# A change to a kernel

A Trainium2 kernel in Tile. Each change is traced through the code before it is run; then its result is given, and at the end why.

## The inputs

From the reference program:

~~~python
D_MODEL = 1024
BATCH = 1
SEQ = 256
DEPTH = 2
N_EVEN = (DEPTH + 1) // 2
N_ODD = DEPTH // 2
HEAD_DIM = 64
ATT_HEADS = D_MODEL // (2 * HEAD_DIM)
ATT_WIDTH = ATT_HEADS * HEAD_DIM
ROPE_DIM = HEAD_DIM // 4
ROPE_THETA = 500000.0
DILATED_BRANCHES = ((128, 1), (512, 4), (2048, 16))
ATT_BLOCK = 128
NEG_INF = -1e30
SSM_WIDTH = D_MODEL - ATT_WIDTH
SSM_GROUP = 16
SSM_GROUPS = SSM_WIDTH // SSM_GROUP
SSM_STATE = 64
EVEN_IN = 3 * ATT_WIDTH + SSM_WIDTH
LRU_WIDTH = D_MODEL
LRU_BLOCKS = 4
LRU_BLOCK_DIM = LRU_WIDTH // LRU_BLOCKS
CONV_WIDTH = 4
RG_C = 8.0
FFN_HIDDEN = -(-8 * D_MODEL // (3 * 256)) * 256
NORM_EPS = 1e-6
GRID_W = 64
ROPE_THETA_2 = 10000.0
Q_BLOCK = 128
EPS = 1e-6
N_MIXERS = 2
N_MEM = 256
MEM_HEADS = 4
MEM_HEAD_DIM = 128
MEM_W = MEM_HEADS * MEM_HEAD_DIM
MLA_HEADS = 8
MLA_Q_RANK = 384
MLA_KV_RANK = 256
MLA_NOPE = 128
MLA_ROPE = 64
MLA_V = 128
MLA_IN_W = MLA_Q_RANK + MLA_KV_RANK + MLA_ROPE
GQA_HEADS = 8
GQA_KV_HEADS = 2
GQA_HEAD_DIM = 128
def setup_inputs(seed=0):
    out = dict(first_inputs(seed))
    for name, value in second_inputs(seed + 1).items():
        if name != "x":
            out[name + "_2"] = value
    return out
def setup_inputs(seed=0):
    import zlib
    import numpy as np
    out = dict(_drawn_inputs(seed))
    spreads = {}
    factors = {'s5_a_re': 8.0,
     'rg_conv_b': 2.902,
     'rg_b_r': 8.0,
     'rg_b_i': 8.0,
     'mem_norm_2': 8.0,
     'norm_mix_2': 6.133,
     'memq_norm_2': 8.0,
     'memk_norm_2': 8.0,
     'mla_q_a_norm_2': 8.0,
     'mla_kv_a_norm_2': 8.0,
     'mla_q_norm_2': 8.0,
     'mla_k_norm_2': 8.0,
     'gqa_q_norm_2': 8.0,
     'gqa_k_norm_2': 8.0}
    for name, (base, spread) in spreads.items():
        noise = np.random.default_rng([zlib.crc32(name.encode()), seed]).standard_normal(out[name].shape)
        drawn = base * np.exp(spread * noise) if base else spread * noise
        out[name] = __import__('jax').numpy.asarray(drawn.astype(out[name].dtype))
    for name, factor in factors.items():
        out[name] = (out[name] * factor).astype(out[name].dtype)
    return out
~~~

## The kernel

This version passes the check below. Parts that the changes do not touch are left out, as marked.

~~~python
import math
from contextlib import ExitStack
import concourse.bass as bass
import concourse.tile as tile
from concourse import mybir
from concourse._compat import with_exitstack
from concourse.masks import make_identity
F32 = mybir.dt.float32
F32R = mybir.dt.float32r
I32 = mybir.dt.int32
AF = mybir.ActivationFunctionType
ALU = mybir.AluOpType
AX = mybir.AxisListType
PSUM = bass.MemoryType.PSUM
P = 128
D = 1024
KD = D // P
FF = 2816
EPS = 1e-6
HALVES = (0, 1)
# ... lines 21 to 81 left out
COLS = {}
def _layout_cols():
    at = 0
# ... lines 85 to 115 left out
class Net:
    def __init__(self, ctx, tc, ins, plan):
        self.tc, self.nc, self.ins, self.plan = tc, tc.nc, ins, plan
# ... lines 119 to 127 left out
        self.const = e(tc.tile_pool(name="const", bufs=1))
# ... lines 129 to 148 left out
    def bank(self):
        return self.mm.tile([P, 512], F32, name=self.name("pm"), tag="pm")
    def tbank(self):
        return self.tr.tile([P, 512], F32, name=self.name("pt"), tag="pt")
    def junkt(self):
        return self.junk.tile([P, 512], F32, name=self.name("j"), tag="j")
    def col(self, name, i=0, n=1):
        at, _ = COLS[name]
# ... lines 157 to 159 left out
    def mul(self, out, a, b):
        return self.tt(out, a, b, ALU.mult)
    def add(self, out, a, b):
# ... lines 163 to 165 left out
    def ts(self, out, a, s1, op0, s2=None, op1=None):
        if op1 is None:
            return self.nc.vector.tensor_scalar(out=out, in0=a, scalar1=s1, scalar2=None, op0=op0)
        return self.nc.vector.tensor_scalar(out=out, in0=a, scalar1=s1, scalar2=s2, op0=op0, op1=op1)
    def stt(self, out, a, s, b, op0, op1):
        return self.nc.vector.scalar_tensor_tensor(out=out, in0=a, scalar=s, in1=b, op0=op0, op1=op1)
    def act(self, out, a, func=AF.Copy, **kw):
        if func == AF.Copy and not isinstance(kw.get("scale", 1.0), float):
            func = AF.Identity
        return self.nc.scalar.activation(out, a, func, **kw)
# ... lines 176 to 184 left out
    def later(self, delay, fn, writes=()):
        self.pending.append((self.pe_time + delay, fn, set(writes)))
# ... lines 187 to 194 left out
    def emit(self, items):
        was, self.running = self.running, True
        for _, fn, _ in items:
# ... lines 198 to 209 left out
    def raw_weights(self, specs):
        out = []
        i = 0
        while i < len(specs):
            group, n = [], 0
            while i < len(specs) and n + specs[i][3] - specs[i][2] <= 1024:
                w = specs[i][3] - specs[i][2]
                group.append((n, w, specs[i]))
# ... lines 218 to 220 left out
            src = self.ins["wall"][self.wall_at : self.wall_at + P * n]
            self.nc.sync.dma_start(out=raw[:, :n], in_=src.rearrange("(p f) -> p f", p=P))
            self.plan.append((self.wall_at, n, [g[2] for g in group]))
            self.wall_at += P * n
            out.append((raw, n, [g[:2] for g in group]))
        return out
    def weights(self, specs):
        out = []
        for raw, n, blocks in self.raw_weights(specs):
            hi = self.wsp.tile([P, 1024], F32R, name=self.name("wh"), tag="wh")
            lo = self.wsp.tile([P, 1024], F32R, name=self.name("wl"), tag="wl")
            self.relief += self.share
            if self.relief >= 1.0:
                self.relief -= 1.0
                self.nc.vector.tensor_copy(hi[:, :n], raw[:, :n])
            else:
                self.act(hi[:, :n], raw[:, :n])
            self.sub(lo[:, :n], raw[:, :n], hi[:, :n].bitcast(F32))
            out += [(hi[:, at : at + w], lo[:, at : at + w]) for at, w in blocks]
        return out
# ... lines 241 to 246 left out
    def group(self, X, h, ws, n, order=None):
        order = list(range(X.K)) if order is None else order
        ps = None
        for k in order:
            self.need((X, h, k))
            if ps is None:
                ps = self.bank()[:, :n]
            self.mm3(ps, X.span(h, k), ws[k], k == order[0], k == order[-1])
        return ps
    def by_weights(self, banks, X, k, ws):
# ... lines 257 to 259 left out
        for f in range(2 * len(banks)):
            o = banks[f // 2][:, (f % 2) * 256 : (f % 2 + 1) * 256]
            w = slice(f * P, (f + 1) * P)
# ... lines 263 to 266 left out
    def wide_t(self, X, mat, c0):
        banks = [self.bank() for _ in (0, 1)]
        for k in range(0, X.K, 4):
            ws = self.weights([(mat, i * P, c0, c0 + 256) for i in range(k, k + 4)])
            for i, (wh, wl) in enumerate(ws, k):
# ... lines 272 to 274 left out
                for f, b in enumerate(banks):
                    w = slice(f * P, (f + 1) * P)
# ... lines 277 to 280 left out
    def wide_sum(self, out, banks):
# ... lines 282 to 284 left out
        for f, b in enumerate(banks):
            self.add(out[:, f * 256 : (f + 1) * 256], b[:, 0:256], c[:, f * 256 : (f + 1) * 256])
    def linear_t(self, X, mat, c0, c1):
        banks = [self.bank() for _ in range((c1 - c0) // 256)]
        for k in range(0, X.K, 2):
            ws = self.weights([(mat, i * P, c0, c1) for i in (k, k + 1)])
            for i in (0, 1):
                self.by_weights(banks, X, k + i, ws[i])
        return banks
# ... lines 294 to 300 stand in the diff
            self.act(out[:, 0:256], ps[:, 0:256])
        self.later(TUNE["rows"], go, [("rows", out.name)])
        return out[:, 0:256], ("rows", out.name)
    def linear32(self, x, mat, c0, c1, sink):
        K = len(x[0])
        ps = [self.bank()[:, : c1 - c0] for h in HALVES]
        k = 0
        for raw, _, blocks in self.raw_weights([(mat, k * P, c0, c1) for k in range(K)]):
            for at, w in blocks:
                for h in HALVES:
                    self.mmul(ps[h], x[h][k], raw[:, at : at + w], k == 0, k == K - 1)
# ... lines 312 to 315 left out
    def linear(self, X, mat, c0, c1, sink, order=None, ahead=(), paired=False):
        order = list(range(X.K)) if order is None else order
        if paired:
            ps = [self.bank()[:, : c1 - c0] for _ in HALVES]
            for i in range(0, X.K, 2):
                ws = ahead[i : i + 2] or self.weights([(mat, k * P, c0, c1) for k in order[i : i + 2]])
# ... lines 322 to 328 left out
        ahead = list(ahead)
        ws = dict(zip(order, ahead + self.weights([(mat, k * P, c0, c1) for k in order[len(ahead) :]])))
        for h in HALVES:
            sink(h, self.group(X, h, ws, c1 - c0, order))
    def rsqrt(self, w, n, out=None):
        z = self.sm(n) if out is None else out
        self.nc.gpsimd.tensor_tensor(out=z, in0=w, in1=self.mhalf[:, 0:n], op=ALU.pow)
        return z
    def sumsq(self, src, width, scale=None):
        parts = []
        scale = math.sqrt(1.0 / width) if scale is None else scale
        for a in src:
            s = self.sm()
            self.act(self.junkt()[:, : a.shape[1]], a, AF.Square, scale=scale, accum_out=s)
            parts.append(s)
        w = self.sm()
        if len(parts) == 1:
            self.ts(w, parts[0], EPS, ALU.add)
        else:
            self.ts(w, parts[0], parts[1], ALU.add, EPS, ALU.add)
        return w
# ... lines 350 to 357 left out
    def transpose4(self, slices):
        pt = self.tbank()
        for i, a in enumerate(slices):
            self.transpose(pt[:, i * P : (i + 1) * P], a)
        return pt
    def parts(self, X, h, k, src, n, gains=None):
# ... lines 364 to 368 left out
        else:
            for i in range(n):
                self.act(hi[:, i], src[:, i], scale=gains[i])
                self.stt(lo[:, i], src[:, i], gains[i], hi[:, i].bitcast(F32), ALU.mult, ALU.subtract)
    def gains(self, name):
        return [self.col(name, i) for i in range(COLS[name][1])]
    def residual(self, X, h, ps, post, gains, last=False, f=None, mean=None):
        x = self.x[h]
        halfs = [x[:, 0:512], x[:, 512:1024]]
        if post is not None:
            w = self.sumsq(ps, D, mean)
            mg = []
            for c in (0, 1):
# ... lines 382 to 384 left out
                else:
                    self.stt(m, ps[c], f, post[c], ALU.mult, ALU.mult)
                mg.append(m)
            r = self.rsqrt(w, 1)
            delay = TUNE["resd"]
            for c in (0, 1):
                self.stt(halfs[c], mg[c], r, halfs[c], ALU.mult, ALU.add)
        else:
            delay = TUNE["resd2"]
            for c in (0, 1):
                if f is None:
                    self.add(halfs[c], ps[c], halfs[c])
                else:
                    self.stt(halfs[c], ps[c], f, halfs[c], ALU.mult, ALU.add)
                if last:
                    self.nc.sync.dma_start(out=self.ins["out"][h, :, c * 512 : (c + 1) * 512], in_=halfs[c])
# ... lines 401 to 403 left out
        return self.rsqrt(self.sumsq(halfs, D), 1)
# ... lines 405 to 411 left out
    def ffn(self, X, r, gate, up, g_at, u_at, down, post, gains, last=False, aside=None):
# ... lines 413 to 422 left out
        rows, key = self.spread_rows(r)
# ... lines 424 to 445 left out
    def rows_out(self, Y, mat, order, tail, gp, gains, last=False, r=(None, None), mean=(None, None)):
        acc = {}
        order = list(order)
        X, R = Operand(self, KD), [None, None]
        def tile(h, k, ws, cs=(0, 1)):
            self.need((Y, h, k))
            if h not in acc:
                acc[h] = [self.bank(), self.bank()]
            for c in cs:
                self.mm3(acc[h][c], Y.span(h, k), ws[c], k == order[0], k == order[-1])
# ... lines 456 to 482 left out
    def attention(self, jobs, Y):
        po = {}
        def finish(i, p3, job, norm):
            if i % 2 == 0:
                po[i] = self.bank()
            bank = po[i - i % 2]
# ... lines 489 to 491 left out
            pt = self.transpose4([p3[:, h, kt * P : (kt + 1) * P] for kt in (0, 1) for h in HALVES])
# ... lines 493 to 535 left out
    def heads_out(self, Y, k, src, scale=1.0):
        hi, lo = Y.both(k, 2)
        src = src.rearrange("p (k f) -> p k f", k=2)
        self.act(hi, src, scale=scale)
        if scale == 1.0:
            self.sub(lo, src, hi.bitcast(F32))
        else:
            self.stt(lo, src, scale, hi.bitcast(F32), ALU.mult, ALU.subtract)
    def head_sumsq(self, src, nh, dh, r=None):
        w = self.sm(nh)
        scale = math.sqrt(1.0 / dh)
        if r is not None:
            scale = self.sm()
            self.ts(scale, r, math.sqrt(1.0 / dh), ALU.mult)
        sq = self.junkt()
        if nh > 4:
            self.act(sq[:, : nh * dh], src, AF.Square, scale=scale)
            self.nc.vector.tensor_reduce(
                out=w, in_=sq[:, : nh * dh].rearrange("p (n d) -> p n d", n=nh), axis=AX.X, op=ALU.add
# ... lines 555 to 557 left out
        self.ts(w, w, EPS, ALU.add)
        return w
    def normed_heads(self, out, src, nh, dh, r, delay, then, writes):
        rs = self.rsqrt(self.head_sumsq(src, nh, dh, r), nh)
        def scaled():
            f = self.sm(nh)
            self.ts(f, rs, r, ALU.mult)
# ... lines 565 to 567 left out
    def memory_kv(self, i, split, X, between):
        R = self.mem_r
# ... lines 570 to 572 left out
        def k_sink(h, ps):
            ke = self.slot()
            def go():
                pt = self.transpose4([ke[:, n * P : (n + 1) * P] for n in range(4)])
                for j in (0, 1):
                    self.act(
                        KT[j].rearrange("p (n t) -> p n t", n=2)[:, :, h * P : (h + 1) * P],
                        pt[:, j * 256 : (j + 1) * 256].rearrange("p (n t) -> p n t", n=2),
                        scale=self.col(f"memk{i}"),
                    )
            self.normed_heads(ke, ps, 4, 128, R[h], TUNE["mkn"], lambda: self.later(TUNE["mkgo"], go, [("mem_kv", i)]), [("mem_kv", i)])
        def v_sink(h, ps):
            self.act(V[h], ps, scale=R[h])
        linear(X, f"w_mem_kv{i}", 0, 512, k_sink)
        if split:
            ahead = self.weights([(f"w_mem_kv{i}", k * P, 512, 1024) for k in range(4)])
            between()
            linear(X, f"w_mem_kv{i}", 512, 1024, v_sink, ahead=ahead)
# ... lines 591 to 594 left out
    def head_factors(self, src, r):
        sc = self.sm(4)
        self.ts(sc, self.rsqrt(self.head_sumsq(src, 4, 128, r), 4), r, ALU.mult, 128.0 ** -0.5, ALU.mult)
        return sc
    def q_mem_sink(self, i, r, state):
        state["q"], state["s"] = [None, None], [None, None]
        def sink(h, ps):
# ... lines 602 to 604 left out
            def go():
                pt = self.transpose4([qe[:, n * P : (n + 1) * P] for n in range(4)])
                qT = self.slot()
                self.act(qT, pt, scale=self.col(f"memq{i}"))
# ... lines 609 to 621 left out
    def axial(self, t, C, S, nh, dh):
        q = dh // 4
        tmp, out = self.slot(), self.slot()
# ... lines 625 to 628 left out
        for b in (0, 1):
            vv = t[:, :n].rearrange("p (m b c) -> p m b c", b=2, c=q)[:, :, 1 - b]
            oo = tmp[:, :n].rearrange("p (m b c) -> p m b c", b=2, c=q)[:, :, b]
# ... lines 632 to 638 left out
        self.add(out[:, :n], out[:, :n], tmp[:, :n])
        return out
    def first_operand(self, src, gain, step=0.0):
        X = Operand(self, KD)
        def go(h, g):
            t = self.slot()
            self.nc.sync.dma_start(out=t, in_=self.ins[src][h, :, g * 512 : (g + 1) * 512])
            self.parts(X, h, 4 * g, t, 4, self.gains(gain)[4 * g : 4 * g + 4])
        for h in HALVES:
            for g in (0, 1):
# ... lines 649 to 654 stand in the diff
        for h in HALVES:
            m = [self.slot() for _ in range(2)]
            X.append([m[k // 4][:, (k % 4) * P : (k % 4 + 1) * P] for k in range(KD)])
            for g in (0, 1):
                self.nc.sync.dma_start(out=m[g], in_=self.ins["memT"][h, :, g * 512 : (g + 1) * 512])
            for k in range(KD):
                self.act(X[h][k], X[h][k], scale=self.col("mem_norm", k))
        return X
    def memory_factors(self):
        for h in HALVES:
            rows = [self.slot() for _ in range(2)]
            for g in (0, 1):
                self.nc.sync.dma_start(out=rows[g], in_=self.ins["mem"][h, :, g * 512 : (g + 1) * 512])
            r = self.const.tile([P, 1], F32, name=f"mem_r{h}")
            self.mem_r.append(self.rsqrt(self.sumsq(rows, D), 1, r))
    def cst(self, n=16):
        return self.s5c.tile([P, n], F32, name=self.name("c"), tag=self.name("ct"))
    def s5_exps(self):
# ... lines 673 to 675 left out
        self.act(dt, self.col("log_dt", 0, 16), AF.Exp)
        self.mul(xr, a_re, dt)
        self.mul(th, a_im, dt)
        self.act(rho, xr, AF.Exp)
        self.act(rho4, xr, AF.Exp, scale=4.0)
        self.s5_base = th, rho, rho4
        self.lru_e = self.const.tile([P, 8], F32, name="lru_e")
        lam = self.col("lam", 0, 8)
        self.stt(self.lru_e, lam, -1.0, lam, ALU.mult, ALU.max)
        self.act(self.lru_e, self.lru_e, AF.Exp, scale=-1.0)
# ... lines 686 to 708 stand in the diff
        nc = self.nc
        cst = self.cst
        a_re, a_im = self.col("a_re", 0, 16), self.col("a_im", 0, 16)
        _, rho, rho4 = self.s5_base
        s1, c1, tmp = self.s5_turn
        def cmul(x, y, out=None):
            r, i = (cst(), cst()) if out is None else out
            self.mul(r, x[0], y[0])
            self.mul(tmp, x[1], y[1])
            self.sub(r, r, tmp)
            self.mul(i, x[0], y[1])
            self.mul(tmp, x[1], y[0])
            self.add(i, i, tmp)
# ... lines 722 to 731 left out
        self.ts(nr, a[0][0], 1.0, ALU.subtract)
        self.mul(den, a_re, a_re)
        self.mul(tmp, a_im, a_im)
        self.add(den, den, tmp)
        nc.vector.reciprocal(den, den)
        self.mul(fr, nr, a_re)
        self.mul(tmp, a[0][1], a_im)
        self.add(fr, fr, tmp)
        self.mul(fr, fr, den)
        self.mul(fi, a[0][1], a_re)
        self.mul(tmp, nr, a_im)
        self.sub(fi, fi, tmp)
        self.mul(fi, fi, den)
        sb, tb = self.s5_bc, self.big()
        self.ts(sb[:, 768:1024], sb[:, 768:1024], -1.0, ALU.mult)
# ... lines 747 to 763 left out
        self.add(bb[1], t1[:, 256:512], t2[:, 0:256])
# ... lines 765 to 773 left out
        def products(um, m, ts):
            w = [t[:, : 32 * m].rearrange("p (i b j) -> p i b j", i=2, b=16) for t in ts]
# ... lines 776 to 779 left out
        def sums(w, m):
            self.sub(self.E[:, :, m : 2 * m], w[0][:, 0], w[1][:, 1])
            self.add(self.F[:, :, m : 2 * m], w[0][:, 1], w[1][:, 0])
        um = [u4]
        def doubling():
            for m in (1, 2, 4, 8, 16):
# ... lines 786 to 791 left out
                yield
                sums(w, m)
                self.sub(rr, rr, ii)
                self.add(ri, ri, ri)
                um.append((rr, ri))
                yield
        steps = doubling()
        step = lambda: next(steps, None)
        down = [t[:, 0:48].rearrange("p (n b) -> p n b", b=16)[:, ::-1] for t in powers]
        for o, (f1, f2), op in ((cw_re, (0, 1), ALU.subtract), (cw_im, (1, 0), ALU.add)):
# ... lines 802 to 808 left out
        self.BA, self.CA = ([self.big(), self.big()] for _ in range(2))
# ... lines 810 to 815 left out
        for o, (x, y), op in ((cw_re, (c_re, c_im), ALU.add), (cw_im, (c_im, c_re), ALU.subtract)):
# ... lines 817 to 822 left out
        for _ in steps:
            pass
        sums(products(um[-1], 32, (t1, t2)), 32)
        for i, c in enumerate((c_re, c_im)):
            pad(C0[i], c, 1)
        def turn(i):
            for g in range(4):
                pt = self.transpose4([self.CA[i][:, n * P : (n + 1) * P] for n in range(4 * g, 4 * g + 4)])
                self.act(self.BA[i][:, g * 512 : (g + 1) * 512], pt)
            pad(self.CA[i], (cw_re, cw_im)[i], 4)
# ... lines 833 to 839 stand in the diff
            k4 = pk.rearrange("p (b r c) -> p b r c", b=4, r=4)
            for b in range(4):
                n = 4 * g + b
                for o, w in ((0, 32), (32, 96)):
                    for i in (0, 1):
                        rhs = C0[i][:, n * 32 : (n + 1) * 32] if o == 0 else self.CA[i][:, n * P : n * P + 96]
                        self.mmul(pk[:32, b * P + o : b * P + o + w], B0[i][:, n * 32 : (n + 1) * 32], rhs, i == 0, i == 1)
            self.add(k4[:32, :, 0], k4[:32, :, 0], dd[:32].rearrange("p (b c) -> p b c", b=16)[:, 4 * g : 4 * g + 4])
# ... lines 848 to 850 left out
    def s5_states(self, U2):
        H = [None, None]
        v = lambda t: t.rearrange("p (b j) -> p b j", b=8)
        def states(g):
            S = [self.bank(), self.bank()]
# ... lines 856 to 863 left out
            self.add(xr, xr, t)
# ... lines 865 to 868 left out
            for x in (xr, xi):
                y = self.slot()
                self.nc.vector.tensor_tensor_scan(out=y, data0=self.decay[g], data1=x, initial=0.0, op0=ALU.mult, op1=ALU.add)
                G.append(v(y)[:, :, 0:63])
# ... lines 873 to 884 left out
            self.add(o, o, t)
            H[g] = hr, hi
        return H, [lambda g=g: states(g) for g in (0, 1)]
    def s5_out(self, U2, H, Y, keys):
        ytm = [self.slot(), self.slot()]
        for g in (0, 1):
            ps = self.bank()
            for b in range(8):
                n = 8 * g + b
                o = ps[:, b * 64 : (b + 1) * 64]
                w, j = slice(n * P, (n + 1) * P), slice(b * 64, (b + 1) * 64)
                self.mmul(o, self.TO[:, w], U2[g][:, j], True, False)
# ... lines 897 to 906 left out
        def turn():
            for h in HALVES:
                pt = self.transpose4([ytm[h][:, k * P : (k + 1) * P] for k in range(4)])
                for g in (0, 1):
                    self.act(
                        yf[g].rearrange("p (k q) -> p k q", k=2)[:, :, h * P : (h + 1) * P],
                        pt[:, g * 256 : (g + 1) * 256].rearrange("p (k q) -> p k q", k=2),
# ... lines 914 to 917 left out
        def glu():
            ws = self.weights([("w_glu", k * P, 0, 512) for k in range(4)])
            for g in (0, 1):
                ps = self.bank()
                for m in (0, 1):
                    o = ps[:, m * 256 : (m + 1) * 256]
                    w = slice((2 * g + m) * P, (2 * g + m + 1) * P)
# ... lines 925 to 931 left out
                self.act(th, ps, AF.Tanh, scale=0.5)
                self.stt(th, th, 1.0, yf[g], ALU.add, ALU.mult)
                self.heads_out(Y, 4 + 2 * g, th, 0.5)
        self.later(TUNE["s5t"], turn, keys)
    def rope(self, h, t):
        v = t.rearrange("p (n d) -> p n d", n=8)
        a, b = v[:, :, 0:8], v[:, :, 8:16]
        cos = self.rcos[:, h * 8 : h * 8 + 8].unsqueeze(1).to_broadcast([P, 8, 8])
        sin = self.rsin[:, h * 8 : h * 8 + 8].unsqueeze(1).to_broadcast([P, 8, 8])
        tmp = self.slot()
        t1, t2, t3, t4 = (tmp[:, i * 64 : (i + 1) * 64].rearrange("p (n d) -> p n d", n=8) for i in range(4))
        self.mul(t1, a, cos)
        self.mul(t2, b, sin)
        self.mul(t3, b, cos)
        self.mul(t4, a, sin)
        self.sub(a, t1, t2)
        self.add(b, t3, t4)
    def first_linear(self, gain, mat, c0, c1, whole, between):
        X, g = Operand(self, KD), self.gains(gain)
        ps = [self.bank()[:, : c1 - c0] for _ in HALVES]
        def load(k, n):
            for h in HALVES:
                cols = slice(k * P, (k + n) * P)
                self.nc.sync.dma_start(out=self.x[h][:, cols], in_=self.ins["x"][h, :, cols])
        def turn(k):
            pt = self.transpose4([self.x[h][:, i * P : (i + 1) * P] for i in (k, k + 1) for h in HALVES])
            return [pt[:, 0:256], pt[:, 256:512]]
        load(0, 2)
        pt = turn(0)
        ws = {}
        for k in range(KD):
            (hi, lo), a = X.both(k), pt[k % 2]
            more = k % 2 == 0 and k + 2 < KD
            coming = {0: (2, 2), 2: (4, 4)}.get(k)
            if k < whole:
                ((raw, _, _),) = self.raw_weights([(mat, k * P, c0, c1)])
# ... lines 968 to 970 left out
                self.ts(b, a, g[k], ALU.mult)
# ... lines 972 to 975 left out
            else:
                if k not in ws:
                    ks = [k] if k < 4 else [k, k + 1]
                    ws = dict(zip(ks, self.weights([(mat, i * P, c0, c1) for i in ks])))
# ... lines 980 to 982 left out
                self.stt(lo, a, g[k], hi.bitcast(F32), ALU.mult, ALU.subtract)
                for h in HALVES:
                    self.mm3(ps[h], X.span(h, k), ws[k], False, k == KD - 1)
            if more:
                ahead = turn(k + 2)
            elif k % 2:
                pt = ahead
            between(k)
        return X, ps
    def even_mixer(self):
# ... lines 993 to 995 left out
        R = []
        ud = self.big()
        U2 = [ud[:, 0:512], ud[:, 512:1024]]
        self.decay = [ud[:, 1024:1536], ud[:, 1536:2048]]
        pos_i = pool.tile([P, 2], I32, name="pos_i")
        pos = pool.tile([P, 2], F32, name="pos")
# ... lines 1002 to 1036 stand in the diff
                for g in (0, 1):
# ... lines 1038 to 1043 stand in the diff
        def qk(h, ps, out):
            t = self.slot()
            self.act(t, ps, scale=R[h])
            self.rope(h, t)
            self.later(TUNE["qk"], lambda: out(self.transpose4([t[:, i * P : (i + 1) * P] for i in range(4)])), ["qk"])
        def q_sink(h, ps):
            qk(h, ps, lambda pt: self.act(qT[h], pt, scale=0.125))
        def k_sink(h, ps):
            def out(pt):
                for g in (0, 1):
                    self.act(
                        kT[g].rearrange("p (i t) -> p i t", i=2)[:, :, h * P : (h + 1) * P],
                        pt[:, g * 256 : (g + 1) * 256].rearrange("p (i t) -> p i t", i=2),
                    )
            qk(h, ps, out)
        def v_sink(h, ps):
            self.act(vz[h], ps, scale=R[h])
        bias = self.const.tile([P, 512], F32, name="dil_bias")
        self.linear(X, "ev_w_in", 512, 1024, k_sink, ahead=ahead, paired=True)
        self.linear(X, "ev_w_in", 0, 512, q_sink)
        self.tc.keep_in_program_order(nc.sync.dma_start(out=bias, in_=self.ins["dil_bias"]))
        whole = self.memory_whole()
        self.linear(X, "ev_w_in", 1024, 1536, v_sink)
        Y = Operand(self, KD)
        with self.tc.issue_after(turned.ins), self.tc.issue_after(evicted.ins):
            turns, inner = self.s5_setup()
        H, states = self.s5_states(U2)
        for name, fns in (("s5a", turns), ("s5b", states), ("s5c", inner)):
            for i, fn in enumerate(fns):
                self.later(TUNE[name] + i * TUNE[name + "d"], fn, ["s5"])
        self.memory_factors()
        def between():
            self.need("qk")
            self.dilated_attention(qT, kT, vz, bias, Y)
# ... lines 1078 to 1082 left out
    def dilated_attention(self, qT, kT, vz, bias, Y):
        nc = self.nc
        def soft(ps, nh, nk, b):
# ... lines 1086 to 1088 left out
            self.add(p3, ps.rearrange("p (n k) -> p n k", n=nh), b.unsqueeze(1).to_broadcast([P, nh, nk]))
            nc.vector.tensor_reduce(out=m, in_=p3, axis=AX.X, op=ALU.max)
            self.ts(m, m, -1.0, ALU.mult)
            for n in range(nh):
                self.act(p3[:, n], p3[:, n], AF.Exp, bias=m[:, n : n + 1], accum_out=l[:, n : n + 1])
            nc.vector.reciprocal(rl, l)
            for n in range(nh):
                self.ts(p3[:, n], p3[:, n], rl[:, n : n + 1], ALU.mult)
            return p3
        def finish(g, e, j, p0, p1, po):
            i = 2 * g + j
            rows = slice(e * 64, e * 64 + 64)
            pt = self.transpose4([p0[:, i], p1[:, j, 0:P], p1[:, j, P:256]])
            pT = self.slot()
            self.act(pT[:, 0:384], pt[:, 0:384])
            o = po[rows, j * 256 : (j + 1) * 256]
            hd = slice((2 * i + e) * 64, (2 * i + e) * 64 + 64)
# ... lines 1106 to 1112 left out
        for e in (0, 1):
            ps = self.bank()
            rows = slice(e * 64, e * 64 + 64)
            for i in range(4):
                self.mmul(
                    ps[:, i * P : (i + 1) * P], qT[0][rows, i * P : (i + 1) * P],
                    kT[i // 2][rows, (i % 2) * 256 : (i % 2) * 256 + P], True, True,
                )
            p0.append(soft(ps, 4, P, bias[:, 0:P]))
        for g in (0, 1):
            po = self.bank()
            for e in (0, 1):
                ps = self.bank()
                rows = slice(e * 64, e * 64 + 64)
                for j in (0, 1):
                    self.mmul(
                        ps[:, j * 256 : (j + 1) * 256], qT[1][rows, (2 * g + j) * P : (2 * g + j + 1) * P],
                        kT[g][rows, j * 256 : (j + 1) * 256], True, True,
                    )
                p1 = soft(ps, 2, 256, bias[:, 256:512])
                for j in (0, 1):
                    self.later(
                        TUNE["dfin"], lambda a=(g, e, j, p0[e], p1, po): finish(*a), [(Y, h, 2 * g + b) for h in HALVES for b in (0, 1)]
                    )
# ... lines 1137 to 1143 stand in the diff
            t = self.slot()
# ... lines 1145 to 1155 stand in the diff
            self.need(("xb", c))
            for k in range(4 * c, 4 * c + 4):
                w = [self.col("conv_w", 8 * i + k) for i in range(4)]
                self.act(xc[:, k], xb[:, k], AF.Identity, scale=w[3], bias=self.col("conv_b", k))
                for lag in (1, 2, 3):
                    self.stt(xc[:, k, lag:], xb[:, k, : 256 - lag], w[3 - lag], xc[:, k, lag:], ALU.mult, ALU.add)
                self.act(v8(XH)[:, k], xc[:, k])
                self.sub(v8(XL)[:, k], xc[:, k], v8(XH)[:, k].bitcast(F32))
        self.linear(X, "od_w_in", 0, 512, x_sink)
        self.later(TUNE["conv"], lambda: conv(0), [("xc", 0)])
        rows, key = self.spread_rows(R)
        banks = self.linear_t(X, "od_w_in", 512, 1024)
# ... lines 1168 to 1180 stand in the diff
        gz = []
        def gate(c):
            for bank in self.linear_t(X, "od_w_in", 1024 + c * 512, 1536 + c * 512):
                z = self.slot()
                self.mul(two(z), two(bank), both)
                gz.append(z)
        ta, ti = v8(self.big()), v8(self.big())
        def gates(b):
            if b < 2:
                self.need(("xc", 0))
            ws = self.weights([("rg", b * 256 + k * P, 0, 512) for k in (0, 1)])
            for q, (dst, bias) in enumerate(((ta, hbr), (ti, hbi))):
                ps = self.bank()
                for m in (0, 1):
                    o = ps[:, m * 256 : (m + 1) * 256]
                    w = slice(q * 256 + m * P, q * 256 + (m + 1) * P)
                    for k in (0, 1):
                        wh, wl = ws[k]
                        xh, xl = v8(XH)[:, 2 * b + k], v8(XL)[:, 2 * b + k]
                        self.mmul(o, wh[:, w], xh, k == 0, False)
                        self.mmul(o, wh[:, w], xl, False, False)
                        self.mmul(o, wl[:, w], xh, False, k == 1)
                    n = 2 * b + m
# ... lines 1204 to 1214 stand in the diff
        self.share = TUNE["lru_share"]
        gates(0)
        gates(1)
        gate(1)
        for z in gz[2:]:
            self.act(z, z, AF.Gelu_apprx_tanh)
        hs, la = v8(self.big()), v8(self.big())
# ... lines 1222 to 1225 left out
        def recur():
            for n in range(0, 8, 2):
                self.act(la[:, n : n + 2], la[:, n : n + 2], AF.Sqrt, scale=0.25)
            for n in range(0, 8, 2):
                s = slice(n, n + 2)
                self.stt(ti[:, s], ti[:, s], 1.0, xc[:, s], ALU.add, ALU.mult)
                self.stt(la[:, s], ta[:, s], 1.0, la[:, s], ALU.add, ALU.mult)
                self.mul(ti[:, s], ti[:, s], la[:, s])
                for k in (n, n + 1):
                    nc.vector.tensor_tensor_scan(out=hs[:, k], data0=ta[:, k], data1=ti[:, k], initial=0.0, op0=ALU.mult, op1=ALU.add)
        self.mem_kv.append(self.memory_kv(1, True, self.mem_x, recur))
# ... lines 1237 to 1246 stand in the diff
        nt = 8 * dim // 512
        pk = [self.slot() for _ in range(nt)]
        for i in range(nt):
            self.nc.sync.dma_start(out=pk[i], in_=self.ins[src][i])
        at = lambda j: pk[j * dim // 512][:, (j * dim) % 512 : (j * dim) % 512 + dim]
        tabs = {}
        for i, who in enumerate(("q", "k")):
            for h in HALVES:
                C, S = (self.rtab.tile([P, dim], F32, name=self.name("rt"), tag=f"rt{who}{h}{j}") for j in range(2))
                self.mul(C, at(2 * h), at(4 + 2 * i))
                self.mul(S, at(2 * h + 1), at(5 + 2 * i))
                tabs[who, h] = (C, S)
        return tabs
    def mla_layer(self, X, R):
# ... lines 1261 to 1266 left out
        def latent(Z, rz, n, gain):
            def f(h, ps):
                z = self.slot()
                self.act(z[:, : n * P], ps[:, : n * P], scale=R[h])
                rz[h] = self.rsqrt(self.sumsq([z[:, : n * P]], n * P), 1)
# ... lines 1272 to 1274 left out
        def kv_sink(h, ps):
            kv_latent(h, ps)
            z = self.slot()
            self.act(z[:, 0:64], ps[:, 256:320], scale=R[h])
            rs = self.rsqrt(self.sumsq([z[:, 0:64]], 64), 1)
            self.ts(z[:, 0:64], z[:, 0:64], rs, ALU.mult)
            t = self.axial(z, *tabs["k", h], 1, 64)
            self.nc.vector.tensor_copy(t[:, 64:128], t[:, 0:64])
            def go():
                pt = self.transpose4([t[:, 0:P]])
                for e in (0, 1):
                    rows = slice(e * 64, e * 64 + 64)
                    self.act(kpT[rows, e * 256 + h * P : e * 256 + (h + 1) * P], pt[rows, 0:P])
# ... lines 1288 to 1291 left out
        self.linear(X, "mla_w_in", 704, 1216, self.q_mem_sink(0, R, mem))
# ... lines 1293 to 1296 left out
        def nope_sink(T, rz, gain, n0, key):
            def sink(h, ps):
                t = self.slot()
                def go():
                    pt = self.transpose4([t[:, i * P : (i + 1) * P] for i in range(4)])
                    self.act(
                        head(T)[:, n0 : n0 + 4, h * P : (h + 1) * P], pt.rearrange("p (n t) -> p n t", n=4), scale=self.col(gain)
# ... lines 1304 to 1339 left out
    def gqa_layer(self, X, R):
# ... lines 1341 to 1345 left out
        def kv_sink(h, ps):
            t = self.slot()
            def turn():
                o = self.axial(t, *tabs["k", h], 2, 128)
                def go():
                    pt = self.transpose4([o[:, i * P : (i + 1) * P] for i in (0, 1)])
                    self.act(head(kT, 2)[:, :, h * P : (h + 1) * P], pt[:, 0:256].rearrange("p (n t) -> p n t", n=2))
                self.later(TUNE["gkgo"], go, ["gk"])
            self.normed_heads(t[:, 0:256], ps[:, 0:256], 2, 128, R[h], TUNE["gkn"], turn, ['gk'])
            self.act(V[:, h * 256 : (h + 1) * 256], ps[:, 256:512], scale=R[h])
        def q_sink(c):
            def sink(h, ps):
                qs[c][h] = self.head_factors(ps, R[h])
                t = self.axial(ps, *tabs["q", h], 4, 128)
                def go():
                    pt = self.transpose4([t[:, i * P : (i + 1) * P] for i in range(4)])
# ... lines 1362 to 1381 left out
    def run(self):
        nc, ins = self.nc, self.ins
        c = self.const
        self.ident = c.tile([P, P], F32, name="ident")
# ... lines 1386 to 1389 left out
        for _ in range(8):
# ... lines 1391 to 1396 left out
        X, R = self.even_mixer()
        self.dump("x_a", X, R)
        X, R = self.ffn(X, R, "gate0", "up0", 0, 0, "down0", 1, "mix_pre1", aside=self.remember)
        self.dump("x_b", X, R)
        X, R = self.odd_mixer(X, R)
        self.dump("x_c", X, R)
        X, R = self.ffn(X, R, "gate1", "up1", 0, 0, "down1", 3, "mix2_0")
        self.dump("x_d", X, R)
        X, R = self.mla_layer(X, R)
        self.dump("x_e", X, R)
        X, R = self.ffn(X, R, "gu2_0", "gu2_0", 0, FF, "down2_0", None, "mix2_1")
        self.dump("x_f", X, R)
        X, R = self.gqa_layer(X, R)
# ... lines 1410 to 1436 left out
def _shape_constants(order):
# ... lines 1438 to 1443 left out
    bias = np.zeros((P, 512), np.float32)
# ... lines 1445 to 1448 left out
    for dim in (64, 128):
# ... lines 1450 to 1453 left out
        cos = np.concatenate([np.cos(ar), np.cos(ar), np.cos(ac), np.cos(ac)], axis=1)
        sin = np.concatenate([-np.sin(ar), np.sin(ar), -np.sin(ac), np.sin(ac)], axis=1)
# ... lines 1456 to 1474 left out
def _arrays(a, plan):
    import numpy as np
    order = _token_order()
    bias, inv, axial = _shape_constants(order)
# ... lines 1479 to 1504 left out
    for at, n, group in plan:
# ... lines 1506 to 1516 left out
    def put(name, v):
        at, n = COLS[name]
# ... lines 1519 to 1535 left out
    for i in range(4):
        at = COLS["conv_w"][0] + 8 * i
# ... lines 1538 to 1543 left out
    rows = np.arange(P)[:, None]
# ... lines 1545 to 1569 left out
    ):
        cos, sin = axial[dim]
        rows = [cos[:P], sin[:P], cos[P:], sin[P:]]
# ... lines 1573 to 1576 left out
~~~

## The check

Each version is built for the chip and then run in the instruction-level simulator with its race detector on. The run must end, and the outputs must be finite and agree with the reference within bounds. A version can fail by a data race, a semaphore race, a deadlock, NaN or inf, wrong values, a read of memory that it has not written, or a refusal by the build. The simulator fills memory that was never written with NaN and refuses most reads of bytes that still belong to an earlier tile. Tile gives a tile its slot at its first write; tiles of one tag take their slots in the order in which the code first writes them, while other ready work may be reordered; a deadlock over slots is found when the kernel is built.

## Change 1, to the kernel above

~~~diff
--- before.py
+++ after.py
@@ -294,7 +294,7 @@
     def spread_rows(self, r):
         out, d = self.slot(), self.slot()
         for h in HALVES:
-            self.ts(d[:, h * P : (h + 1) * P], self.ident, r[h], ALU.mult)
+            self.mark = self.ts(d[:, h * P : (h + 1) * P], self.ident, r[h], ALU.mult)
         def go():
             ps = self.tbank()
             self.mmul(ps[:, 0:256], self.ones, d[:, 0:256], True, True)
@@ -649,6 +649,8 @@
                 self.later((2 * h + g) * step, lambda h=h, g=g: go(h, g), [(X, h, 4 * g + k) for k in range(4)])
         return X
     def remember(self):
+        with self.tc.issue_after(self.mark.ins):
+            self.lru_setup()
         self.mem_x = self.first_operand("memT", "mem_norm", TUNE["mem"])
     def memory_whole(self):
         X = []
@@ -686,23 +688,23 @@
     def lru_setup(self):
         lam = self.col("lam", 0, 8)
         e = self.lru_e
-        m4, hbr, hbi, s, s2 = (self.const.tile([P, 8], F32, name=n) for n in ("m4", "hbr", "hbi", "lru_s", "lru_s2"))
-        self.lru_cols = m4, hbr, hbi
+        m4, m4h, hbr, hbi, s, s2 = (
+            self.const.tile([P, 8], F32, name=n) for n in ("m4", "m4h", "hbr", "hbi", "lru_s", "lru_s2")
+        )
+        self.lru_cols = m4, m4h, hbr, hbi
         self.ts(s, e, 2.0, ALU.add)
         self.nc.vector.reciprocal(s, s)
         self.mul(s, s, e)
         self.mul(s2, s, s)
         self.ts(e, s2, 1.0 / 19.0, ALU.mult, 1.0 / 17.0, ALU.add)
-        yield
         for n in (15, 13, 11, 9, 7, 5, 3, 1):
             self.mul(e, e, s2)
             self.ts(e, e, 1.0 / n, ALU.add)
-            if n in (11, 5):
-                yield
         self.mul(e, e, s)
         self.ts(s, lam, 0.0, ALU.min)
         self.ts(s, s, 4.0, ALU.mult)
         self.stt(m4, e, -8.0, s, ALU.mult, ALU.add)
+        self.ts(m4h, m4, -0.5, ALU.mult)
         self.ts(hbr, self.col("b_r", 0, 8), 0.5, ALU.mult)
         self.ts(hbi, self.col("b_i", 0, 8), 0.5, ALU.mult)
     def s5_setup(self):
@@ -833,7 +835,8 @@
         dd = self.slot()
         nc.sync.dma_start(out=dd[:32], in_=self.ins["s5_d"])
         self.TO = self.big()
-        nc.gpsimd.memset(self.TO, 0.0)
+        for i in range(4):
+            nc.gpsimd.memset(self.TO[:, i * 512 : (i + 1) * 512], 0.0)
         t4 = self.TO.rearrange("p (b r c) -> p b r c", b=16, r=4)
         def inner(g):
             pk = self.bank()
@@ -1002,35 +1005,25 @@
         ang, sin, cos, tmp = (pool.tile([P, 32], F32, name=n) for n in ("ang", "sin", "cos", "sctmp"))
         self.rsin, self.rcos = sin[:, 0:16], cos[:, 0:16]
         self.s5_turn = sin[:, 16:32], cos[:, 16:32], tmp[:, 16:32]
-        sums = []
         def angles():
             nc.vector.tensor_copy(pos, pos_i)
             nc.vector.tensor_copy(ang[:, 16:32], self.s5_base[0])
             for h in HALVES:
                 self.ts(ang[:, h * 8 : h * 8 + 8], self.col("inv_freq", 0, 8), pos[:, h : h + 1], ALU.mult)
             self.reduce_angle(ang, tmp)
+            self.act(sin, ang, AF.Sin)
+            self.act(cos, tmp, AF.Sin)
         def between(k):
             if k == 3:
                 nc.sync.dma_start(out=pos_i, in_=self.ins["pos"])
-            if k in (1, 2, 3):
-                next(lru, None)
-            if k == 5:
-                for i in HALVES:
-                    sums.append(self.sumsq([self.x[i][:, 0:512], self.x[i][:, 512:1024]], D))
-                angles()
-            if k == 6:
-                for _ in lru:
-                    pass
-        lru = self.lru_setup()
         with self.tc.manual_schedule(engines={nc.vector.engine, nc.tensor.engine, nc.scalar.engine}):
             X, ps = self.first_linear("mix_pre0", "ev_w_in", 1536, 2048, 2, between)
-            for w in sums:
-                R.append(self.rsqrt(w, 1))
-            ahead = self.weights([("ev_w_in", k * P, 512, 1024) for k in range(4)])
+            ahead = []
+            for i in HALVES:
+                ahead += self.weights([("ev_w_in", k * P, 512, 1024) for k in (2 * i, 2 * i + 1)])
+                R.append(self.rsqrt(self.sumsq([self.x[i][:, 0:512], self.x[i][:, 512:1024]], D), 1))
             self.s5_bc = self.big()
             self.tc.keep_in_program_order(nc.sync.dma_start(out=self.s5_bc[:, 0:1024], in_=self.ins["s5_bc"]))
-            self.act(sin, ang, AF.Sin)
-            self.act(cos, tmp, AF.Sin)
             for h in HALVES:
                 u = self.slot()
                 evicted = self.act(u, ps[h], scale=R[h])
@@ -1038,6 +1031,8 @@
                     turned = nc.vector.transpose(
                         U2[g].rearrange("p (b j) -> p b j", b=8)[:, :, h * 32 : h * 32 + 32], u[:, g * 256 : (g + 1) * 256]
                     )
+        with self.tc.issue_after(turned.ins), self.tc.issue_after(evicted.ins):
+            angles()
         qk_big = self.big()
         qT, kT = ([qk_big[:, i * 512 : (i + 1) * 512] for i in ij] for ij in ((0, 1), (2, 3)))
         vz = [self.slot(), self.slot()]
@@ -1137,7 +1132,7 @@
                 self.poll()
     def odd_mixer(self, X, R):
         nc = self.nc
-        m4, hbr, hbi = self.lru_cols
+        m4, m4h, hbr, hbi = self.lru_cols
         v8 = lambda t: t.rearrange("p (k t) -> p k t", k=8)
         xb, xc = v8(self.big()), v8(self.big())
         def x_sink(h, ps):
@@ -1145,11 +1140,10 @@
             self.act(t, ps, scale=R[h])
             def go():
                 pt = self.transpose4([t[:, i * P : (i + 1) * P] for i in range(4)])
-                for i in range(4):
-                    self.act(
-                        xb[:, i, h * P : (h + 1) * P].rearrange("p (j r) -> p r j", r=4),
-                        pt[:, i * P : (i + 1) * P].rearrange("p (r j) -> p r j", r=4),
-                    )
+                self.act(
+                    xb[:, 0:4, h * P : (h + 1) * P].rearrange("p k (j r) -> p k r j", r=4),
+                    pt.rearrange("p (k r j) -> p k r j", k=4, r=4),
+                )
             self.later(TUNE["xbgo"], go, [("xb", 0)])
         XH, XL = self.big(F32R), self.big(F32R)
         def conv(c):
@@ -1168,13 +1162,11 @@
         self.need(key)
         for i, bank in enumerate(banks):
             for j in (0, 1):
-                for h in HALVES:
-                    at = slice(h * P, (h + 1) * P)
-                    self.mul(
-                        xb[:, 4 + 2 * i + j, at].rearrange("p (j r) -> p r j", r=4),
-                        bank[:, j * 256 + h * P : j * 256 + (h + 1) * P].rearrange("p (r j) -> p r j", r=4),
-                        rows[:, at].rearrange("p (r j) -> p r j", r=4),
-                    )
+                self.mul(
+                    xb[:, 4 + 2 * i + j].rearrange("p (h j r) -> p h r j", h=2, r=4),
+                    bank[:, j * 256 : (j + 1) * 256].rearrange("p (h r j) -> p h r j", h=2, r=4),
+                    rows.rearrange("p (h r j) -> p h r j", h=2, r=4),
+                )
         conv(1)
         two = lambda a: a.rearrange("p (a q) -> p a q", a=2)
         both = rows.unsqueeze(1).to_broadcast([P, 2, 256])
@@ -1204,11 +1196,8 @@
                     self.act(dst[:, n], o, AF.Tanh, scale=0.5, bias=bias[:, n : n + 1])
         def decays(c):
             for n in range(4 * c, 4 * c + 4):
-                self.ts(la[:, n], ta[:, n], 1.0, ALU.add, m4[:, n : n + 1], ALU.mult)
-            for n in range(4 * c, 4 * c + 4):
-                self.act(ta[:, n], la[:, n], AF.Exp)
-            for n in range(4 * c, 4 * c + 4, 2):
-                self.act(la[:, n : n + 2], la[:, n : n + 2], AF.Tanh, scale=-0.5)
+                self.act(la[:, n], ta[:, n], AF.Tanh, scale=m4h[:, n : n + 1], bias=m4h[:, n : n + 1])
+                self.act(ta[:, n], ta[:, n], AF.Exp, scale=m4[:, n : n + 1], bias=m4[:, n : n + 1])
         gate(0)
         for z in gz:
             self.act(z, z, AF.Gelu_apprx_tanh)
@@ -1237,10 +1226,8 @@
         Y = Operand(self, KD)
         self.share = 0.0
         for i, z in enumerate(gz):
-            for j in (0, 1):
-                for h in HALVES:
-                    o = z[:, j * 256 + h * P : j * 256 + (h + 1) * P].rearrange("p (r j) -> p r j", r=4)
-                    self.mul(o, o, hs[:, 2 * i + j, h * P : (h + 1) * P].rearrange("p (j r) -> p r j", r=4))
+            o = z.rearrange("p (m r j) -> p m r j", m=4, r=4)
+            self.mul(o, o, hs[:, 2 * i : 2 * i + 2].rearrange("p k (h j r) -> p (k h) r j", h=2, r=4))
             self.heads_out(Y, 2 * i, z)
         return self.project_out(Y, "od_w_out", 2, "ffn_pre1")
     def rope_tables(self, src, dim, nq):
~~~

### Trace

1. The hunks, in order.
   - `spread_rows`: the vector `ts` that writes `d` is kept as `self.mark`.
   - `remember`: calls `lru_setup()` inside `issue_after(self.mark.ins)`.
   - `lru_setup`: loses its three `yield` points and gains const tile `m4h` [P, 8]; the `lru_cols` tuple grows to four.
   - `s5_setup`: one GpSimd memset of `self.TO` becomes four of 512 columns.
   - `even_mixer`: `sums`, the `lru` generator and the early `angles()` go. `ahead` is built from two `weights` calls interleaved with `sumsq` and `rsqrt`. Both `AF.Sin` calls move into `angles()`, which runs after the manual region.
   - `odd_mixer`: four-way unpack; one 3-free-dimension `act` from the transpose bank to `xb`; one `mul` in place of two; `decays` goes from `ts`, Exp, Tanh to two ACTIVATEs.
   - Output product: four `mul` calls per `z` become one.

2. Who sets `self.mark` before `remember` reads it? `remember` is passed as `aside=self.remember` to the first `ffn`. There `rows, key = self.spread_rows(r)` runs the two `ts` calls at once; only `go` is deferred. So `mark` is the second call's instruction (h = 1). `.ins` is already taken from `turned` and `evicted`, both results of engine calls, and `ts` returns one too. The line that calls `aside` is left out of `ffn`; the printed code does not place it before or after `spread_rows`. Nothing printed contradicts a call after it, so no fault is shown.

3. Does `lru_setup` work as a plain call? With every `yield` gone it is an ordinary function, so its body runs. Its input `e = self.lru_e` is made by `s5_exps` with `self.act(self.lru_e, self.lru_e, AF.Exp, scale=-1.0)` in a const tile. The other reads are `lam`, `b_r` and `b_i` columns. The old caller, `lru = self.lru_setup()`, is deleted along with its `next(lru, None)` and `for _ in lru`, so no second run spoils the in-place `e`. `self.lru_cols` is set during ffn 0, and `odd_mixer` is called after it in `run`. The reader unpacks four names. The edges to `mark` point backwards on one engine, so they form no cycle. Growth is 32 bytes per partition.

4. The memsets: i = 0 covers 0:512, i = 1 covers 512:1024, i = 3 covers 1536:2048. `t4` with b=16, r=4 uses 2048 columns, so all are covered. The new `i` is local to `s5_setup`; `turn(i)` has its own parameter and `inner` its own loop. GpSimd writes SBUF here, not PSUM. Later writers of `TO` are ordered by the tracked tile accesses.

5. `ahead` in two calls: each spec is 512 wide, and `raw_weights` packs up to 1024, so the old call made groups (k 0,1) and (k 2,3). The new calls make (0,1) for i = 0 and (2,3) for i = 1: the same two `wh`/`wl` pairs and the same `wall_at` advances, in the same order. `ahead` ends with four entries and `linear(..., paired=True)` slices `ahead[i : i + 2]`, as before. `s5_bc` still follows both loads.

6. Can the manual order on ScalarE and VectorE block itself? Taking the ScalarE conversion path, ScalarE has: hi of pair 0, two Squares for x[0], hi of pair 1, two Squares for x[1], then `u` for h = 0 and h = 1. VectorE has: lo of pair 0, `ts` for w0, lo of pair 1, `ts` for w1, then transposes. If `relief` moves a hi copy to VectorE, it still stands directly before its lo. GpSimd, outside the manual set, does `pow` after each `ts`. Each wait points to something earlier: `ts` w0 on Squares 0, pow 0 on w0, `u` on pow. No back edge exists. Small tiles are now first written s, s, w, z for each h, in the order the code writes them. The `sm` buffer count is left out, but fewer intermediate tiles are outstanding at once than with both `w` held from k == 5.

7. Is `self.x` complete when squared? `load(0, 2)` runs first, and `coming` holds `(2, 2)` at k = 0 and `(4, 4)` at k = 2, so all eight column blocks come from `first_linear`, which now ends before `sumsq`. R has both entries before `evicted = self.act(u, ps[h], scale=R[h])`.

8. Are the angles ready for their readers? `pos_i` is still loaded at k == 3. `angles` writes `pos`, then `ang` columns 16:32 from `s5_base[0]` and 0:16 by h. It calls `reduce_angle(ang, tmp)`, whose body is left out, and then both Sin calls, in the same internal order as before. First readers are `rope` through `k_sink` and `s5_setup` through `s1, c1, tmp = self.s5_turn`; both are emitted later. `cmul` uses `tmp` as scratch, after `self.act(cos, tmp, AF.Sin)` in program order, so that write-after-read is tracked. The `issue_after` edges point to `turned` and `evicted`, both already emitted. This closes.

9. The `xb` write: the old destination for block i was h*128 + 4j + r from bank column i*128 + 32r + j. The new `"p k (j r) -> p k r j"` gives steps 256, 1, 4 with counts 4, 4, 32; the source gives 128, 32, 1. At k = 3, r = 3, j = 31 the source is 384 + 96 + 31 = 511, the last column of one bank, and the destination is block 3, h*128 + 127. It is equal for all k. Is the shape legal? There are three free dimensions. The Trainium skill's SBUF page says an operand is a start address with step/count pairs in a 4-D layout, while partitions are carried separately; three pairs fit.

10. The `rows` product: destination steps for h, r, j are 128, 1, 4; bank and `rows` have 128, 32, 1, with `rows` 256 wide. For h = 1, r = 2, j = 5: destination 128 + 22, source 128 + 69, as the old line had. For a tensor-tensor operation the Trainium skill's page on DVE scalar operands names three 3-D patterns; three free dimensions fit. Only one input is in PSUM, which is legal on VectorE.

11. `decays`: the old result was la = tanh(-0.5·m4·(ta + 1)) and ta = exp(m4·(ta + 1)). The new first line gives tanh(m4h·ta + m4h) with `m4h` = -0.5·m4, an exact scaling. The second gives exp(m4·ta + m4). Is `ta` overwritten too soon? For each n, `la` reads `ta[:, n]` first, then Exp replaces it in place; the next n touches another slice. The affine step is one fused rounding (ScalarE page of the Trainium skill), so ta near -1 loses nothing large. Per-partition scale together with bias already appears in `conv`, and the columns are [P, 1]. `recur` still finds a in `ta` and (1-a)/(1+a) in `la`.

12. The output product: `z` splits as m, r, j with steps 128, 32, 1. `hs[:, 2i:2i+2]` has k step 256 and h step 128, so (k h) merges to step 128, count 4; r has step 1 and j step 4. At m = 3 that is k = 1, h = 1, matching the old `j*256 + h*P` against `hs[:, 2i+1, 128:]`. For i = 3 the slice is 6:8, inside eight. Output equals input `o` elementwise with the same pattern, so in-place order is safe. The merge is a uniform stride, hence expressible; no printed line merges two axes in `rearrange`, which leaves a small doubt about the builder only.

13. Weighing: no read precedes its writer, every index map equals the old one, and the interleaved manual order has only backward waits. The riskiest new access is `la[:, n]` and `ta[:, n]` sharing `ta` in place; it closes by the order of the two `act` lines in `decays`. Remaining doubt lies in the hidden point where `ffn` calls `aside` and in the merged axes. The forecast is that the version passes.

Verdict before the run: it passes the check (chance of passing: 85 in 100).

### Result

The version passed the check. It also gave the right result on a Trainium2 chip.

## Why change 1 passed

A near version read memory that it had not written, or went out of bounds:

~~~text
RuntimeError: Attempt to read data for sbuf tensor cos_128 (id: 23) accessed memory that's uninitialized
~~~

From that version to this one:

~~~diff
--- before.py
+++ after.py
@@ -1032,4 +1032,6 @@
                         U2[g].rearrange("p (b j) -> p b j", b=8)[:, :, h * 32 : h * 32 + 32], u[:, g * 256 : (g + 1) * 256]
                     )
+        with self.tc.issue_after(turned.ins), self.tc.issue_after(evicted.ins):
+            angles()
         qk_big = self.big()
         qT, kT = ([qk_big[:, i * 512 : (i + 1) * 512] for i in ij] for ij in ((0, 1), (2, 3)))
@@ -1060,5 +1062,4 @@
         Y = Operand(self, KD)
         with self.tc.issue_after(turned.ins), self.tc.issue_after(evicted.ins):
-            angles()
             turns, inner = self.s5_setup()
         H, states = self.s5_states(U2)
~~~

The change takes the Sin evaluations out of the manual region and moves them into `angles()`, run later. The easiest thing to break is the first reader of `cos`. `self.linear(X, "ev_w_in", 512, 1024, k_sink, ...)` runs `qk`, which calls `self.rope(h, t)` at once; only the transpose and the `out` call go to `self.later`. `rope` starts with `self.mul(t1, a, cos)`, where `cos` is a slice of `self.rcos`.

The line that keeps it right is `angles()` under `issue_after(turned.ins)` and `issue_after(evicted.ins)`, directly before `qk_big = self.big()`. So `self.act(cos, tmp, AF.Sin)` is written in the code before any `rope`. The `issue_after` edges only hold it behind the transposes and the evictions.

The near version called `angles()` beside `self.s5_setup()`, after the k, q and v linears. No earlier write of `cos` then existed for the reads to depend on. The message says `cos_128` was read uninitialized; the reader is likely that first `mul`, since the message names none. The rule comes from the code and the message: a tile's write must precede its read in the traced code. The same call stands in the passing version, only earlier. The chip run covers the passing version; the near one on a chip is not run.

The trace in hindsight. Step 8 decided it: "First readers are `rope` through `k_sink` and `s5_setup`", with both emitted after `angles()`; the near version's message fits that reading. Step 13 ranked the in-place use of `ta` as riskiest, while the near run shows that the place of `angles()` was the tight spot. The pass settles two open doubts: the hidden point where `ffn` calls `aside` (step 2) comes after `self.mark` is set, and the builder accepts the merged axes of step 12. Steps 2, 3, 6, 7 and 8 rested partly on left-out lines: the `aside` call, the caller of `s5_exps`, the `sm` buffer count, the call that uses `coming`, and the body of `reduce_angle`.

To carry over. When a block that fills a shared table is moved later in a Tile kernel, find every function that reads the table as soon as it is called, such as `rope` inside a sink, and check that the block is still written in the code before the first such call. An ordering helper such as `issue_after` only delays instructions and does not supply that order.
